# A change to a kernel

A Trainium2 kernel in Tile. Each change is traced through the code before it is run; then its result is given, and at the end why.

## The inputs

From the reference program:

~~~python
D_MODEL = 2048
BATCH = 1
SEQ = 128
DEPTH = 1
DEC_BATCH = 1
DEC_SEQ = 128
PAST_LEN = 128
GRID_W = 64
HEAD_DIM = 128
A_HEADS = 8
A_KV_HEADS = 2
A_GROUP = A_HEADS // A_KV_HEADS
A_WINDOW = 128
BLOCK = 128
B_HEADS = 8
NA_ROWS_MAX = 8
NA_COLS = 16
D_FF = 4 * D_MODEL
ROPE_THETA = 10000.0
EPS = 1e-6
NEG = -1e30
Q_BLOCK = 128
A_Q = A_HEADS * HEAD_DIM
A_KV = A_KV_HEADS * HEAD_DIM
B_QKV = B_HEADS * HEAD_DIM
SPLIT_POINTS = (A_Q, A_Q + A_KV, A_Q + 2 * A_KV, A_Q + 2 * A_KV + B_QKV,
                A_Q + 2 * A_KV + 2 * B_QKV, A_Q + 2 * A_KV + 3 * B_QKV,
                A_Q + 2 * A_KV + 3 * B_QKV + D_MODEL)
IN_WIDTH = A_Q + 2 * A_KV + 3 * B_QKV + 2 * D_MODEL
SCALE = HEAD_DIM ** -0.5
kernel_name = "hybrid_dit_window_gqa_natten_prefix_step"
_drawn_inputs = setup_inputs
def setup_inputs(seed: int = 0) -> dict:
    key = jax.random.key(seed)
    ks = jax.random.split(key, 24)
    f32 = jnp.float32
    def nrm(k, shape, scale):
        return jax.random.normal(k, shape, f32) * scale
    return {
        "x_prompt": nrm(ks[0], (BATCH, SEQ, D_MODEL), 1.0),
        "x_sample": nrm(ks[1], (DEC_BATCH, DEC_SEQ, D_MODEL), 1.0),
        "cache_a_k": nrm(ks[2], (DEC_BATCH, DEPTH, PAST_LEN, A_KV_HEADS, HEAD_DIM), 1.0),
        "cache_a_v": nrm(ks[3], (DEC_BATCH, DEPTH, PAST_LEN, A_KV_HEADS, HEAD_DIM), 1.0),
        "cache_b_k": nrm(ks[4], (DEC_BATCH, DEPTH, PAST_LEN, B_HEADS, HEAD_DIM), 1.0),
        "cache_b_v": nrm(ks[5], (DEC_BATCH, DEPTH, PAST_LEN, B_HEADS, HEAD_DIM), 1.0),
        "c": nrm(ks[6], (DEC_BATCH, D_MODEL), 1.0),
        "c_ctx": nrm(ks[7], (D_MODEL,), 1.0),
        "norm1_w": 1.0 + nrm(ks[8], (DEPTH, D_MODEL), 0.01),
        "norm2_w": 1.0 + nrm(ks[9], (DEPTH, D_MODEL), 0.01),
        "w_ada": nrm(ks[10], (DEPTH, D_MODEL, 6 * D_MODEL), D_MODEL ** -0.5),
        "b_ada": nrm(ks[11], (DEPTH, 6 * D_MODEL), 0.01),
        "w_in": nrm(ks[12], (DEPTH, D_MODEL, IN_WIDTH), D_MODEL ** -0.5),
        "q_norm_a": 1.0 + nrm(ks[13], (DEPTH, HEAD_DIM), 0.01),
        "k_norm_a": 1.0 + nrm(ks[14], (DEPTH, HEAD_DIM), 0.01),
        "q_norm_b": 1.0 + nrm(ks[15], (DEPTH, HEAD_DIM), 0.01),
        "k_norm_b": 1.0 + nrm(ks[16], (DEPTH, HEAD_DIM), 0.01),
        "sink_a": nrm(ks[17], (DEPTH, A_HEADS), 0.5),
        "rpb_b": nrm(ks[18], (DEPTH, B_HEADS, 2 * NA_ROWS_MAX - 1, 2 * NA_COLS - 1), 0.1),
        "w_br_a": nrm(ks[19], (DEPTH, A_Q, D_MODEL), A_Q ** -0.5),
        "w_br_b": nrm(ks[20], (DEPTH, B_QKV, D_MODEL), B_QKV ** -0.5),
        "w_out": nrm(ks[21], (DEPTH, D_MODEL, D_MODEL), D_MODEL ** -0.5),
        "w_up": nrm(ks[22], (DEPTH, D_MODEL, D_FF), D_MODEL ** -0.5),
        "w_down": nrm(ks[23], (DEPTH, D_FF, D_MODEL), D_FF ** -0.5),
    }
def setup_inputs(seed=0):
    import zlib
    import numpy as np
    out = dict(_drawn_inputs(seed))
    spreads = {}
    factors = {'cache_a_k': 2.736,
     'norm1_w': 6.395,
     'norm2_w': 32.191,
     'b_ada': 3.235,
     'q_norm_a': 8.0,
     'k_norm_a': 5.731,
     'q_norm_b': 8.0,
     'k_norm_b': 5.521,
     'sink_a': 8.0,
     'rpb_b': 8.0,
     'cache_a_v': 8.0,
     'cache_b_k': 8.0,
     'cache_b_v': 8.0}
    for name, (base, spread) in spreads.items():
        noise = np.random.default_rng([zlib.crc32(name.encode()), seed]).standard_normal(out[name].shape)
        drawn = base * np.exp(spread * noise) if base else spread * noise
        out[name] = __import__('jax').numpy.asarray(drawn.astype(out[name].dtype))
    for name, factor in factors.items():
        out[name] = (out[name] * factor).astype(out[name].dtype)
    return out
~~~

## The kernel

This version passes the check below.

~~~python
from contextlib import ExitStack
import numpy as np
import concourse.bass as bass
import concourse.tile as tile
from concourse import mybir
from concourse._compat import with_exitstack
from concourse.masks import make_identity
F32 = mybir.dt.float32
F32R = mybir.dt.float32r
BF16 = mybir.dt.bfloat16
AF = mybir.ActivationFunctionType
OP = mybir.AluOpType
AX = mybir.AxisListType
P = 128
D = 2048
KC = D // P
HD = 128
NH = 8
GRID_W = 64
NA_COLS = 16
DFF = 8192
EPS = 1e-6
NEG = -1e30
SCALE = HD ** -0.5
GEN = 48
JOB_GAP = 5
JOB_AT = (0, 1, 3, 6, 8)
POST_AT = {("kvA", 0): -3, ("qA", 0): 0, ("qA", 1): 3, ("kB", 0): 6, ("qB", 0): 9, ("kB", 1): 13, ("qB", 1): 17}
LA = 4
T_AT = (4, 4)
PREP_IN = (4, 6)
LA_OUT = {3: 3, 4: 2, 5: 2, 6: 2, 7: 2, 8: 2}
RL = 4
G1_AT, G1_GAP = 12, 5
SS_AT, SS_GAP = 2, 3.2
PIECES = [[2 * i, 2 * i + 1] for i in range(8)]
G2_GAP = 6
CHUNKS = [2, 2, 2, 2, 4, 4]
ADA_AT = [None, 3, 12, 20, 26, 31, 40, 48]
XS_AT = {1: 6, 2: 16, 3: 34}
COL = {"qA": 0, "kvA": 1024, "qB": 1536, "kB": 2560, "vB": 3584, "gA": 4608, "gB": 6656}
@with_exitstack
def tile_hybrid_step(ctx: ExitStack, tc: tile.TileContext, a):
    nc = tc.nc
    ctx.enter_context(tc.manual_schedule())
    cp = ctx.enter_context(tc.tile_pool(name="consts", bufs=1))
    gp = ctx.enter_context(tc.tile_pool(name="gen", bufs=GEN))
    sp = ctx.enter_context(tc.tile_pool(name="small", bufs=6))
    pacc = ctx.enter_context(tc.tile_pool(name="pacc", bufs=4, space=bass.MemoryType.PSUM))
    paux = ctx.enter_context(tc.tile_pool(name="paux", bufs=4, space=bass.MemoryType.PSUM))
    act, dve, pe, pool, sync = nc.scalar, nc.vector, nc.tensor, nc.gpsimd, nc.sync
    def G(name, dt=F32):
        return gp.tile([P, 1024], dt, name=name, tag="g")
    def SM(n, name):
        return sp.tile([P, 32], F32, name=name, tag="s", bufs=14)[:, :n]
    def bank(name, pool_=None):
        return (pool_ or paux).tile([P, 512], F32, name=name, tag="b")
    def copy(out, in_):
        act.activation(out, in_, AF.Copy)
    def split(hi, lo, full):
        copy(hi, full)
        dve.tensor_tensor(lo, full, hi.bitcast(F32), op=OP.subtract)
    cols = cp.tile([P, 160], F32, name="cols")
    act.dma_start(cols, a["cols"])
    xnT = [G(f"xnT{g}").rearrange("p (k s t) -> p k s t", k=4, s=2) for g in range(4)]
    for g in range(4):
        sync.dma_start(xnT[g].rearrange("p k s t -> p (k s t)"), a["xT"][g])
    baT = cols[:, 32:128].rearrange("p (a k) -> p a k", k=KC)
    nwT = cols[:, 128:160].rearrange("p (a k) -> p a k", k=KC)
    wm = G("wm", BF16)[:, 0:512]
    dve.memset(wm, 0.0)
    def warm(n):
        ps = bank("ps_warm")
        for _ in range(n):
            pe.matmul(ps, wm[:, 0:P], wm, start=True, stop=True)
    onef = cp.tile([P, P], F32, name="onef")
    dve.memset(onef, 1.0)
    pw = cp.tile([P, 64], F32, name="pw")
    pool.memset(pw, -0.5)
    cpad = cp.tile([P, KC, 32], F32, name="cpad")
    pool.memset(cpad, 0.0)
    ident = cp.tile([P, P], F32, name="ident")
    make_identity(nc, ident)
    first = SM(1, "first")
    act.activation(first, pw[:, 0:1], AF.Sigmoid)
    def rsqrt(out, in_, add):
        n = in_.shape[-1]
        t = SM(n, "rs")
        pool.tensor_scalar(t, in_, add, None, op0=OP.add)
        pool.tensor_tensor(out, t, pw[:, :n], op=OP.pow)
    ones = cp.tile([P, P], F32R, name="ones")
    dve.tensor_copy(ones, onef)
    warm(10)
    ps_ss = bank("ps_ss")
    def square_x(g, eng):
        sq = G("sq")
        full = xnT[g].rearrange("p k s t -> p (k s t)")
        for e, c in eng:
            if e == "A":
                act.activation(sq[:, c], full[:, c], AF.Square)
            else:
                dve.tensor_tensor(sq[:, c], full[:, c], full[:, c], op=OP.mult)
        for i in range(8):
            pe.matmul(ps_ss[:, i % 2:i % 2 + 1], sq[:, P * i:P * i + P], onef[:, 0:1], start=g == 0 and i == 0,
                      stop=g == 3 and i == 7)
    lo_, hi_ = slice(0, 512), slice(512, 1024)
    square_x(0, [("A", lo_), ("D", hi_)])
    warm(2)
    sg = SM(32, "sg")
    act.activation(sg, cols[:, 0:32], AF.Sigmoid)
    dve.tensor_tensor(cpad[:, :, 0:2].rearrange("p k s -> p s k"),
                      cols[:, 0:32].rearrange("p (s k) -> p s k", s=2),
                      sg.rearrange("p (s k) -> p s k", s=2), op=OP.mult)
    for g in range(1, 4):
        square_x(g, [("A", lo_), ("D", hi_)])
    r = SM(2, "r")
    dve.tensor_scalar(r, ps_ss[:, 0:2], 1.0 / D, EPS, op0=OP.mult, op1=OP.add)
    pool.tensor_tensor(r, r, pw[:, 0:2], op=OP.pow)
    rD, rB = cp.tile([P, 2, P], F32, name="rD"), cp.tile([P, 256], F32, name="rB")
    ps_r = bank("ps_r")[:, 0:256]
    for s in range(2):
        dve.tensor_scalar(rD[:, s, :], ident, r[:, s:s + 1], None, op0=OP.mult)
    pe.matmul(ps_r, onef, rD.rearrange("p s t -> p (s t)"), start=True, stop=True)
    copy(rB, ps_r)
    def x_scale(g, k0=0, k1=4):
        v = xnT[g][:, k0:k1].rearrange("p k s t -> p k (s t)")
        dve.tensor_tensor(v, v, rB.unsqueeze(1).to_broadcast([P, k1 - k0, 256]), op=OP.mult)
    def wsrc(w, k0, c0):
        return w[k0 // 2, c0 // 512]
    wsteps = []
    cal = {}
    def at(i, fn):
        cal.setdefault(i, []).append(fn)
    pre = {}
    loads = []
    def load_at(i, fn):
        loads.append((i, len(loads), fn))
    def add_step(src, mm, key, half=0):
        st = {"half": half, "mm": mm, "key": key, "i": len(wsteps)}
        wsteps.append(st)
        def load():
            st["raw"] = G("raw")
            sync.dma_start(st["raw"], src)
        load_at(st["i"] - LA, load)
    def add_w(w, k0, c0, mm, key):
        for half in range(2):
            add_step(wsrc(w, k0 + 2 * half, c0), mm, key, half)
    def prep_hi(st):
        st["hi"] = G("wH", F32R)
        copy(st["hi"], st["raw"])
    def prep_lo(st, k):
        if k == 0:
            st["lo"] = G("wL", F32R)
        c = slice(512 * k, 512 * k + 512)
        dve.tensor_tensor(st["lo"][:, c], st["raw"][:, c], st["hi"].bitcast(F32)[:, c], op=OP.subtract)
    def prep(st):
        if "hi" not in st:
            prep_hi(st)
        if "lo" not in st:
            st["lo"] = G("wL", F32R)
            dve.tensor_tensor(st["lo"], st["raw"], st["hi"].bitcast(F32), op=OP.subtract)
        st.pop("raw")
        st["hl"] = tuple(st.pop(n).rearrange("p (k n) -> p k n", k=2) for n in ("hi", "lo"))
    prep_next = [0]
    def prep_to(end):
        while prep_next[0] < min(len(wsteps), end):
            prep(wsteps[prep_next[0]])
            prep_next[0] += 1
    la_at = {}
    def run():
        loads.sort(key=lambda x: x[:2])
        for st in wsteps:
            while loads and loads[0][0] <= st["i"] + RL:
                loads.pop(0)[2]()
            for j in sorted(j for j in pre if j <= st["i"]):
                for fn in pre.pop(j):
                    fn()
            prep_to(st["i"] + la_at.get(st["i"], LA) + 1)
            st["mm"](st)
            st["hl"] = None
            for fn in cal.pop(st["i"], []):
                fn()
    def mm3(acc, stat, st, first, last, order=(0, 1)):
        wh, wl = st["hl"]
        for k in range(2):
            kk = 2 * st["half"] + k
            for tb in order:
                sh, sl = stat(kk, tb)
                f, l = first and k == 0, last and k == 1
                pe.matmul(acc[tb], sh, wh[:, k, :], start=f, stop=False)
                pe.matmul(acc[tb], sh, wl[:, k, :], start=False, stop=False)
                pe.matmul(acc[tb], sl, wh[:, k, :], start=False, stop=l)
    def ada_load(box, part, c0, kq):
        for i in range(2):
            box[kq, i] = G("araw").rearrange("p (k n) -> p k n", k=2)
            sync.dma_start(box[kq, i].rearrange("p k n -> p (k n)"), a["w_gate"][part // 3, 2 * kq + i, c0 // 512])
    def pair_load(box, nsub, fb):
        for q in range(4):
            box[fb, q] = G("araw")
            sync.dma_start(box[fb, q], a["w_pair"][nsub, fb][:, 1024 * q:1024 * q + 1024])
    def pair_mm(box, j, fb):
        if j == 0:
            box["ps"] = bank("ps_ada")
        for q in range(4):
            raw = box.pop((fb, q)).rearrange("p (k n) -> p k n", k=4)
            for k in range(4):
                pe.matmul(box["ps"][32 * k:32 * k + 32, 256 * j:256 * j + 256], cpad[:, 4 * q + k, :], raw[:, k, :],
                          start=j == 0 and q == 0, stop=j == 1 and q == 3, tile_position=(0, 32 * k))
    def ada_evac(box, n=512):
        box["S"] = sp.tile([P, 512], F32, name="S", tag="S", bufs=2)
        copy(box["S"][:, 0:n], box.pop("ps")[:, 0:n])
    mod = {}
    def ada_cols(box, nsub, k0, nk):
        if nsub not in mod:
            mod[nsub] = (cp.tile([P, KC, 2], F32, name=f"shT{nsub}"), cp.tile([P, KC, 2], F32, name=f"scT{nsub}"))
        shT, scT = mod[nsub]
        ps = bank("ps_sel")
        for i in range(2 * nk):
            pe.transpose(ps[:, i * P:(i + 1) * P], box["S"][:, i * P:(i + 1) * P], ident)
        ks = slice(k0, k0 + nk)
        t = SM(4 * nk, "t")
        dve.tensor_reduce(t.rearrange("p (i m) -> p i m", m=2),
                          ps[:, 0:2 * nk * P].rearrange("p (i j m) -> p i m j", j=4, m=32)[:, :, 0:2, :],
                          axis=AX.X, op=OP.add)
        tv = t.rearrange("p (k w s) -> p w k s", w=2, s=2)
        for w, dst in ((1, scT), (0, shT)):
            b = baT[:, 3 * nsub + w, ks].unsqueeze(2).to_broadcast([P, nk, 2])
            dve.tensor_tensor(dst[:, ks, :], tv[:, w], b, op=OP.add)
        dve.scalar_tensor_tensor(scT[:, ks, :], scT[:, ks, :], 1.0,
                                 nwT[:, nsub, ks].unsqueeze(2).to_broadcast([P, nk, 2]), op0=OP.add, op1=OP.mult)
    hH, hL = [None] * 4, [None] * 4
    def make_h(k0, nk):
        shT, scT = mod[0]
        g = k0 // 4
        if k0 % 4 == 0:
            hH[g], hL[g] = (G(f"h{x}{g}", F32R).rearrange("p (k s t) -> p k s t", k=4, s=2) for x in "HL")
        for kk in range(k0, k0 + nk):
            for s in range(2):
                v = xnT[g][:, kk % 4, s, :]
                if s:
                    dve.tensor_scalar(v, v, scT[:, kk, s:s + 1], shT[:, kk, s:s + 1], op0=OP.mult, op1=OP.add)
                else:
                    act.activation(v, v, AF.Identity, scale=scT[:, kk, s:s + 1], bias=shT[:, kk, s:s + 1])
    def split_h(k0, nk):
        g, ks = k0 // 4, slice(k0 % 4, k0 % 4 + nk)
        split(hH[g][:, ks], hL[g][:, ks], xnT[g][:, ks])
    def h_stat(g):
        return lambda kk, tb: (hH[g][:, kk, tb, :], hL[g][:, kk, tb, :])
    w_in = a["w_in"]
    first_units = [("qA", 0), ("qA", 1), ("kvA", 0), ("qB", 0), ("qB", 1), ("kB", 0), ("kB", 1), ("vB", 0), ("vB", 1)]
    late_units = []
    nf = len(first_units)
    units = {}
    def start_steps(u, k0, nk):
        box = {}
        def mm(st, kt):
            if kt == 0:
                box["acc"] = [bank("acc", pacc) for _ in range(2)]
            acc = box["acc"]
            wh, wl = st["hl"]
            last = kt + 2 == nk
            for k in range(2):
                g, kg = divmod(k0 + kt + k, 4)
                for tb in range(2):
                    sh, sl = hH[g][:, kg, tb, :], hL[g][:, kg, tb, :]
                    pe.matmul(acc[tb], sh, wh[:, k, :], start=kt == 0 and k == 0, stop=False)
                    pe.matmul(acc[tb], sh, wl[:, k, :], start=False, stop=False)
                    pe.matmul(acc[tb], sl, wh[:, k, :], start=False, stop=last and k == 1)
            if not last:
                return
            if k0 == 0:
                units[u] = G(f"u_{u[0]}{u[1]}").rearrange("p (s n) -> p s n", s=2)
            for tb in range(2):
                if k0 == 0:
                    copy(units[u][:, tb, :], acc[tb])
                else:
                    dve.tensor_tensor(units[u][:, tb, :], units[u][:, tb, :], acc[tb], op=OP.add)
            box.clear()
        for kt in range(0, nk, 2):
            add_step(wsrc(w_in, k0 + kt, COL[u[0]] + 512 * u[1]), lambda st, kt=kt: mm(st, kt), u)
    def pre_at(i, fn):
        pre.setdefault(i, []).append(fn)
    def mod_pair(f):
        box, k0 = {}, 2 * f
        if f == 0:
            for j in range(2):
                pair_load(box, 0, j)
            for fn in [lambda: pair_mm(box, 0, 0), lambda: pair_mm(box, 1, 1), lambda: x_scale(0, 0, 2),
                       lambda: ada_evac(box), lambda: prep_hi(wsteps[0]), lambda: ada_cols(box, 0, 0, 2),
                       lambda: make_h(0, 2), lambda: prep_lo(wsteps[0], 0), lambda: split_h(0, 2),
                       lambda: prep_lo(wsteps[0], 1), lambda: x_scale(0, 2, 4)]:
                pre_at(0, fn)
            return
        i = ADA_AT[f]
        for j in range(2):
            load_at(i, lambda j=j: pair_load(box, 0, k0 + j))
            at(i, lambda j=j: pair_mm(box, j, k0 + j))
        at(i, lambda: ada_evac(box))
        at(i + 1, lambda: ada_cols(box, 0, k0, 2))
        at(i + 2, lambda: make_h(k0, 2))
        at(i + 3, lambda: split_h(k0, 2))
    for f in range(8):
        mod_pair(f)
    for g, i in XS_AT.items():
        at(i, lambda g=g: x_scale(g))
    k0 = 0
    for nk in CHUNKS:
        for u in first_units:
            start_steps(u, k0, nk)
        k0 += nk
    def unit(w, c0, ktiles, stat, evac, key, order="both"):
        box = {}
        n = len(ktiles)
        for j, k0 in enumerate(ktiles):
            def mm(st, j=j):
                if j == 0 and st["half"] == 0:
                    box["acc"] = [bank("acc", pacc) for _ in range(2)]
                mm3(box["acc"], stat(j), st, j == 0 and st["half"] == 0, j == n - 1 and st["half"] == 1)
                if j == n - 1 and st["half"] == 1:
                    evac(box["acc"])
            add_w(w, k0, c0, mm, key)
    def unit_raw(u):
        def evac(acc):
            units[u] = G(f"u_{u[0]}{u[1]}").rearrange("p (s n) -> p s n", s=2)
            for tb in range(2):
                copy(units[u][:, tb, :], acc[tb])
        return evac
    for u in late_units:
        unit(w_in, COL[u[0]] + 512 * u[1], [0, 4, 8, 12], h_stat, unit_raw(u), u)
    gates = {}
    sig_from = [10 ** 9]
    def unit_gate(u):
        def evac(acc):
            gates[u] = G(f"g_{u[0]}{u[1]}").rearrange("p (s n) -> p s n", s=2)
            for tb in range(2):
                act.activation(gates[u][:, tb, :], acc[tb], AF.Sigmoid if u in direct else AF.Copy)
        return evac
    direct = {("gA", 2), ("gA", 3)}
    for u in [("gB", n) for n in range(4)] + [("gA", n) for n in range(4)]:
        unit(w_in, COL[u[0]] + 512 * u[1], [0, 4, 8, 12], h_stat, unit_gate(u), u)
    def end_of(key):
        return max(st["i"] for st in wsteps if st["key"] == key)
    K2 = {}
    def load_consts():
        K2["rc"] = cp.tile([P, 2, 4, 32], F32, name="rope")
        sync.dma_start(K2["rc"].rearrange("p a b c -> p (a b c)"), a["rope"])
        wb = cp.tile([P, 4, HD], F32, name="wb")
        for n, name in enumerate(("q_norm_a", "k_norm_a", "q_norm_b", "k_norm_b")):
            sync.dma_start(wb[:, n, :], a[name][0].partition_broadcast(P))
        dve.tensor_scalar(wb, wb, float(HD) ** 0.5, None, op0=OP.mult)
        K2["wb"] = {"qA": wb[:, 0, :], "kvA": wb[:, 1, :], "qB": wb[:, 2, :], "kB": wb[:, 3, :]}
        sk = cp.tile([P, 2, NH], F32, name="sink")
        sync.dma_start(sk[:, 0, :], a["sink_a"][0].partition_broadcast(P))
        dve.tensor_scalar(sk[:, 1, :], sk[:, 0, :], -1.0, None, op0=OP.mult)
        K2["sink"], K2["nsink"] = sk[:, 0, :], sk[:, 1, :]
        ca = G("cacheA").rearrange("p (a h d) -> p a h d", a=4, h=2)
        sync.dma_start(ca[:, 0], a["cache_a_kT"])
        sync.dma_start(ca[:, 1], a["cache_a_v"][0, 0])
        kT, cbv = (G(n).rearrange("p (h d) -> p h d", h=NH) for n in ("kTcB", "cbv"))
        sync.dma_start(kT, a["cache_b_kT"])
        sync.dma_start(cbv, a["cache_b_v"][0, 0])
        K2["ca"], K2["kTcA"], K2["kTcB"], K2["cbv"] = ca, ca[:, 0], kT, cbv
    def load_bias():
        bias = G("bias").rearrange("p (h r c) -> p h r c", h=NH, r=2)
        sync.dma_start(bias.rearrange("p h r c -> p (h r c)"), a["rpb_qk"])
        for r in range(2):
            q = slice(r * GRID_W, (r + 1) * GRID_W)
            for r2 in range(2):
                n = GRID_W - NA_COLS
                v = bias[q, :, r2, 0:n]
                pool.affine_select(v, v, [[0, NH], [1, n]], OP.is_ge, NEG, base=NA_COLS // 2, channel_multiplier=-1)
                v = bias[q, :, r2, NA_COLS:]
                pool.affine_select(v, v, [[0, NH], [-1, n]], OP.is_ge, NEG, base=NA_COLS // 2 - 1 - NA_COLS,
                                   channel_multiplier=1)
        K2["bias"] = bias.rearrange("p h r c -> p h (r c)")
    s0 = len([st for st in wsteps if st["key"] in first_units])
    load_at(s0 - nf - 8, load_consts)
    load_at(s0 - nf - 6, load_bias)
    T = {}
    qk = {}
    def qk_stat(u, nh):
        raw = units[u]
        sq = G("sq").rearrange("p (s h d) -> p s h d", s=2, d=HD)[:, :, 0:nh, :]
        for s in range(2):
            act.activation(sq[:, s].rearrange("p h d -> p (h d)"), raw[:, s, 0:nh * HD], AF.Square)
        ssq, r = SM(2 * nh, "ssq"), SM(2 * nh, "rq")
        dve.tensor_reduce(ssq.rearrange("p (s h) -> p s h", s=2), sq, axis=AX.X, op=OP.add)
        rsqrt(r, ssq, HD * EPS)
        qk[u] = sq, r
    def qk_apply(u, nh):
        name, raw = u[0], units[u]
        x4 = raw.rearrange("p s (h d) -> p s h d", d=HD)[:, :, 0:nh, :]
        sq, r = qk.pop(u)
        w = K2["wb"][name]
        for s in range(2):
            for h in range(nh):
                dve.scalar_tensor_tensor(x4[:, s, h, :], x4[:, s, h, :], r[:, s * nh + h:s * nh + h + 1], w,
                                         op0=OP.mult, op1=OP.mult)
        if name in ("qA", "kvA"):
            rc = K2["rc"]
            y = x4[:, 1].rearrange("p h (b c) -> p h b c", c=32)
            t2 = sq[:, 0].rearrange("p h (b c) -> p h b c", c=32)
            for h in range(nh):
                dve.tensor_tensor(t2[:, h, 0::2, :], y[:, h, 1::2, :], rc[:, 1, 0::2, :], op=OP.mult)
                dve.tensor_tensor(t2[:, h, 1::2, :], y[:, h, 0::2, :], rc[:, 1, 1::2, :], op=OP.mult)
            cosb = rc[:, 0].rearrange("p b c -> p (b c)").unsqueeze(1).to_broadcast([P, nh, HD])
            dve.tensor_tensor(x4[:, 1], x4[:, 1], cosb, op=OP.mult)
            dve.tensor_tensor(x4[:, 1], x4[:, 1], sq[:, 0], op=OP.add)
        if name == "kvA":
            pool.dma_start(a["new_a_k"][0, 0].rearrange("t h d -> t (h d)"), raw[:, 0, 0:256])
            pool.dma_start(a["new_a_v"][0, 0].rearrange("t h d -> t (h d)"), raw[:, 0, 256:512])
        if name == "kB":
            pool.dma_start(a["new_b_k"][0, 0, :, 4 * u[1]:4 * u[1] + 4, :].rearrange("t h d -> t (h d)"), raw[:, 0, :])
    def qk_T(u, nh):
        x4 = units[u].rearrange("p s (h d) -> p s h d", d=HD)
        t = G(f"T_{u[0]}{u[1]}").rearrange("p (s h d) -> p s h d", s=2, d=HD)
        for s in range(2):
            ps = bank("ps_qT")
            for h in range(nh):
                pe.transpose(ps[:, h * P:(h + 1) * P], x4[:, s, h, :], ident)
            copy(t[:, s, 0:nh, :].rearrange("p h d -> p (h d)"), ps[:, 0:nh * P])
        T[u] = t
    def v_out(u):
        pool.dma_start(a["new_b_v"][0, 0, :, 4 * u[1]:4 * u[1] + 4, :].rearrange("t h d -> t (h d)"), units[u][:, 0, :])
    e0 = end_of(("vB", 1))
    post_at = {u: e0 + i for u, i in POST_AT.items()}
    for u, i in post_at.items():
        nh = 2 if u[0] == "kvA" else 4
        assert i >= end_of(u)
        at(i, lambda u=u, nh=nh: qk_stat(u, nh))
        at(i + 2, lambda u=u, nh=nh: qk_apply(u, nh))
        at(i + 5, lambda u=u, nh=nh: qk_T(u, nh))
    for n in range(2):
        at(end_of(("vB", n)), lambda n=n: v_out(("vB", n)))
    oH, oL = {}, {}
    def att_job(mix, s, g):
        st = {}
        nb = 1 + s
        nk = P * nb
        def kT(h, b):
            if mix == "A":
                return T["kvA", 0][:, s, g, :] if b == 0 else K2["kTcA"][:, g, :]
            return T["kB", g][:, s, h, :] if b == 0 else K2["kTcB"][:, 4 * g + h, :]
        def v(h, b):
            if mix == "A":
                return units["kvA", 0][:, s, 256 + g * P:256 + (g + 1) * P] if b == 0 else K2["ca"][:, 1, g, :]
            return units["vB", g][:, s, h * P:(h + 1) * P] if b == 0 else K2["cbv"][:, 4 * g + h, :]
        def scores():
            q = T["q" + mix, g]
            st["S"] = []
            for i in range(nb):
                st["S"].append(bank("ps_S"))
            hb = 4 // nb
            for h in range(4):
                for b in range(nb):
                    o = ((h % hb) * nb + b) * P
                    pe.matmul(st["S"][h // hb][:, o:o + P], q[:, s, h, :], kT(h, b), start=True, stop=True)
        def softmax():
            hb = 4 // nb
            prob = st["P"] = G("prob").rearrange("p (h k) -> p h k", h=4)
            mx, nm, den = SM(4, "mx"), SM(4, "nm"), SM(4, "den")
            sv = [x.rearrange("p (h k) -> p h k", h=hb) for x in st["S"]]
            if mix == "B" and s == 1:
                for i in range(nb):
                    hs = slice(i * hb, (i + 1) * hb)
                    dve.scalar_tensor_tensor(prob[:, hs, 0:P], sv[i][:, :, 0:P], SCALE,
                                             K2["bias"][:, 4 * g + i * hb:4 * g + (i + 1) * hb, :], op0=OP.mult, op1=OP.add)
                    act.activation(prob[:, hs, P:2 * P], sv[i][:, :, P:2 * P], AF.Copy, scale=SCALE)
                dve.tensor_reduce(mx, prob[:, :, 0:nk], axis=AX.X, op=OP.max)
                dve.tensor_scalar(nm, mx, -1.0, None, op0=OP.mult)
                for h in range(4):
                    act.activation(prob[:, h, 0:nk], prob[:, h, 0:nk], AF.Exp, bias=nm[:, h:h + 1], accum_out=den[:, h:h + 1])
            else:
                for i in range(nb):
                    dve.tensor_reduce(mx[:, i * hb:(i + 1) * hb], sv[i], axis=AX.X, op=OP.max)
                if mix == "A":
                    dve.scalar_tensor_tensor(nm, mx, -SCALE, K2["nsink"][:, 4 * g:4 * g + 4], op0=OP.mult, op1=OP.min)
                else:
                    dve.tensor_scalar(nm, mx, -SCALE, None, op0=OP.mult)
                for h in range(4):
                    act.activation(prob[:, h, 0:nk], sv[h // hb][:, h % hb, :], AF.Exp, bias=nm[:, h:h + 1], scale=SCALE,
                                   accum_out=den[:, h:h + 1])
            st["den"] = den
            if mix == "A":
                st["es"] = es = SM(4, "es")
                dve.tensor_tensor(es, nm, K2["sink"][:, 4 * g:4 * g + 4], op=OP.add)
                act.activation(es, es, AF.Exp)
        def normalise():
            den, prob = st["den"], st["P"]
            if mix == "A":
                dve.tensor_tensor(den, den, st["es"], op=OP.add)
            rd = SM(4, "rd")
            dve.reciprocal(rd, den)
            for h in range(4):
                dve.tensor_scalar(prob[:, h, 0:nk], prob[:, h, 0:nk], rd[:, h:h + 1], None, op0=OP.mult)
        def probs_T():
            st["PT"] = G("probT").rearrange("p (b h q) -> p b h q", b=2, h=4)
            for b in range(nb):
                ps = bank("ps_PT")
                for h in range(4):
                    pe.transpose(ps[:, h * P:(h + 1) * P], st["P"][:, h, b * P:(b + 1) * P], ident)
                copy(st["PT"][:, b].rearrange("p h q -> p (h q)"), ps)
        def values():
            ps = bank("ps_o")
            if mix == "A":
                for b in range(nb):
                    pe.matmul(ps, v(0, b), st["PT"][:, b].rearrange("p h q -> p (h q)"), start=b == 0, stop=b == nb - 1)
            else:
                for h in range(4):
                    for b in range(nb):
                        pe.matmul(ps[:, h * P:(h + 1) * P], v(h, b), st["PT"][:, b, h, :], start=b == 0, stop=b == nb - 1)
            if (mix, g) not in oH:
                oH[mix, g], oL[mix, g] = (G(f"o{x}{mix}{g}", F32R).rearrange("p (h s q) -> p h s q", h=4, s=2) for x in "HL")
            psv = ps.rearrange("p (h q) -> p h q", h=4)
            copy(oH[mix, g][:, :, s, :], psv)
            dve.tensor_tensor(oL[mix, g][:, :, s, :], psv, oH[mix, g][:, :, s, :].bitcast(F32), op=OP.subtract)
        return scores, softmax, normalise, probs_T, values
    t = 0
    for mix, s, g in [("A", 0, 0), ("A", 1, 0), ("A", 0, 1), ("A", 1, 1), ("B", 0, 0), ("B", 1, 0), ("B", 0, 1), ("B", 1, 1)]:
        need = [post_at["kvA", 0] + 6, post_at["qA", g] + 6] if mix == "A" else [
            post_at["kB", g] + 6, post_at["qB", g] + 6, end_of(("vB", g)) + 1]
        t = max([t + JOB_GAP] + need)
        for i, f in zip(JOB_AT, att_job(mix, s, g)):
            at(t + i, f)
    att_end = t + JOB_AT[-1]
    def sigmoids():
        for u in gates:
            if u not in direct:
                t = gates[u].rearrange("p s n -> p (s n)")
                act.activation(t, t, AF.Sigmoid)
    sig_at = end_of(("gA", 1)) + 2
    assert att_end < sig_at, (att_end, sig_at)
    at(sig_at, sigmoids)
    mH, mL = [None] * 4, [None] * 4
    mt = {}
    def tT(src, hi, lo):
        for s in range(2):
            ps = bank("ps_T")
            for k in range(4):
                pe.transpose(ps[:, k * P:(k + 1) * P], src[:, s, k * P:(k + 1) * P], ident)
            psv = ps.rearrange("p (k t) -> p k t", k=4)
            copy(hi[:, :, s, :], psv)
            dve.tensor_tensor(lo[:, :, s, :], psv, hi[:, :, s, :].bitcast(F32), op=OP.subtract)
    def HL(name):
        return [G(name + x, F32R).rearrange("p (k s t) -> p k s t", k=4, s=2) for x in "HL"]
    def br_unit(n):
        def evac_a(acc):
            for s in range(2):
                dve.tensor_tensor(gates["gA", n][:, s, :], gates["gA", n][:, s, :], acc[s], op=OP.mult)
        def evac_b(acc):
            gb = gates.pop(("gB", n))
            ga = gates.pop(("gA", n))
            for s in range(2):
                dve.tensor_tensor(gb[:, s, :], gb[:, s, :], acc[s], op=OP.mult)
                dve.tensor_tensor(ga[:, s, :], ga[:, s, :], gb[:, s, :], op=OP.add)
            mt[n] = ga
        def stat(mix):
            return lambda j: (lambda kk, tb: (oH[mix, j][:, kk, tb, :], oL[mix, j][:, kk, tb, :]))
        unit(a["w_br_a"], 512 * n, [0, 4], stat("A"), evac_a, ("ya", n))
        unit(a["w_br_b"], 512 * n, [0, 4], stat("B"), evac_b, ("yb", n))
        def trans():
            mH[n], mL[n] = HL(f"m{n}")
            tT(mt.pop(n), mH[n], mL[n])
        at(end_of(("yb", n)) + 2, trans)
    br0 = len(wsteps)
    for n in range(4):
        br_unit(n)
    x1 = {}
    gbc = {}
    xin = [a["x_prompt"][0], a["x_sample"][0]]
    def load_x(n):
        x1[n] = G(f"x1_{n}").rearrange("p (s n) -> p s n", s=2)
        for s in range(2):
            sync.dma_start(x1[n][:, s, :], xin[s][:, n * 512:(n + 1) * 512])
    ssq2 = cp.tile([P, 2, 4], F32, name="ssq2")
    def resid(which, acc, n, s):
        t = sp.tile([P, 512], F32, name="t", tag="S", bufs=2)
        dve.tensor_tensor(t, gbc[which, n][:, s, :], acc, op=OP.mult)
        dve.tensor_tensor(x1[n][:, s, :], x1[n][:, s, :], t, op=OP.add)
    def square_sum(n, s):
        t = sp.tile([P, 512], F32, name="t", tag="S", bufs=2)
        act.activation(t, x1[n][:, s, :], AF.Square, accum_out=ssq2[:, s, n:n + 1])
    def m_stat(j):
        return lambda kk, tb: (mH[j][:, kk, tb, :], mL[j][:, kk, tb, :])
    for n in range(4):
        at(br0 + 8 * n, lambda n=n: load_x(n))
    h2 = {}
    def out_unit(n):
        def evac(acc):
            for s in range(2):
                resid("g1", acc[s], n, s)
                square_sum(n, s)
        unit(a["w_out"], 512 * n, [0, 4, 8, 12], m_stat, evac, ("out", n))
    def split_unit(w, c0, stat, evac_s, key, mid):
        box = {"hl": []}
        tiles = [{} for _ in range(4)]
        def pass_s(s, at_k):
            for j in range(8):
                st = box["hl"][j]
                for k in range(2):
                    kk = 2 * (j % 2) + k
                    sh, sl = stat(j // 2)(kk, s)
                    pe.matmul(box["acc"][s], sh, st[0][:, k, :], start=j == 0 and k == 0, stop=False)
                    pe.matmul(box["acc"][s], sh, st[1][:, k, :], start=False, stop=False)
                    pe.matmul(box["acc"][s], sl, st[0][:, k, :], start=False, stop=j == 7 and k == 1)
                for fn in at_k.get(j, []):
                    fn()
            evac_s(box["acc"][s], s)
        for j in range(4):
            def mm(st, j=j):
                jj = 2 * j + st["half"]
                if jj == 0:
                    box["acc"] = [bank("acc", pacc) for _ in range(2)]
                box["hl"].append(st["hl"])
                stt = st["hl"]
                for k in range(2):
                    kk = 2 * st["half"] + k
                    sh, sl = stat(j)(kk, 0)
                    pe.matmul(box["acc"][0], sh, stt[0][:, k, :], start=jj == 0 and k == 0, stop=False)
                    pe.matmul(box["acc"][0], sh, stt[1][:, k, :], start=False, stop=False)
                    pe.matmul(box["acc"][0], sl, stt[0][:, k, :], start=False, stop=jj == 7 and k == 1)
                for fn in mid.get((0, jj), []):
                    fn()
                if jj == 7:
                    evac_s(box["acc"][0], 0)
                    pass_s(1, {i: mid.get((1, i), []) for i in range(8)})
                    box.clear()
            add_w(w, 4 * j, c0, mm, key)
    for n in range(3):
        out_unit(n)
    h2f, h2H, h2L = {}, {}, {}
    def norm2(s):
        sst, ms, r = SM(1, "ss"), SM(1, "ms"), SM(1, "r")
        dve.tensor_reduce(sst, ssq2[:, s, :], axis=AX.X, op=OP.add)
        dve.tensor_scalar(ms, sst, 1.0 / D, None, op0=OP.mult)
        rsqrt(r, ms, EPS)
        prep_to(end_of(("out", 3)) + 1 + PREP_IN[s])
        for n in range(4):
            if n not in h2f:
                h2f[n] = G(f"h2f{n}").rearrange("p (s n) -> p s n", s=2)
            if n % 2:
                act.activation(h2f[n][:, s, :], x1[n][:, s, :], AF.Copy, scale=r)
            else:
                dve.tensor_scalar(h2f[n][:, s, :], x1[n][:, s, :], r, None, op0=OP.mult)
    def norm2_T(s, g):
        shT, scT = mod[1]
        if g not in h2H:
            h2H[g], h2L[g] = HL(f"h2{g}")
        ps = bank("ps_h2")
        for k in range(4):
            pe.transpose(ps[:, k * P:(k + 1) * P], h2f[g][:, s, k * P:(k + 1) * P], ident)
        full = h2f[g][:, s, :].rearrange("p (k t) -> p k t", k=4)
        for k in range(4):
            kk = 4 * g + k
            if g % 2:
                dve.tensor_scalar(full[:, k, :], ps[:, k * P:(k + 1) * P], scT[:, kk, s:s + 1], shT[:, kk, s:s + 1],
                                  op0=OP.mult, op1=OP.add)
            else:
                act.activation(full[:, k, :], ps[:, k * P:(k + 1) * P], AF.Identity,
                               scale=scT[:, kk, s:s + 1], bias=shT[:, kk, s:s + 1])
    def norm2_split(s, g):
        split(h2H[g][:, :, s, :], h2L[g][:, :, s, :], h2f[g][:, s, :].rearrange("p (k t) -> p k t", k=4))
    def norm2_at(p, s):
        T, S = (lambda g: lambda: norm2_T(s, g)), (lambda g: lambda: norm2_split(s, g))
        j = T_AT[s]
        return {(p, j): [T(0), T(1), S(0)], (p, j + 1): [T(2), T(3), S(1)], (p, j + 2): [S(2), S(3)]}
    def evac_out3(acc, s):
        resid("g1", acc, 3, s)
        square_sum(3, s)
        norm2(s)
    split_unit(a["w_out"], 512 * 3, m_stat, evac_out3, ("out", 3), norm2_at(1, 0))
    aH, aL = {}, {}
    up_r = {}
    def h2_stat(j):
        return lambda kk, tb: (h2H[j][:, kk, tb, :], h2L[j][:, kk, tb, :])
    def up_evac(n, acc, s):
        if n not in up_r:
            up_r[n] = G(f"up{n}").rearrange("p (s n) -> p s n", s=2)
        act.activation(up_r[n][:, s, :], acc, AF.Relu)
        act.activation(up_r[n][:, s, :], up_r[n][:, s, :], AF.Square)
    def up_T(n):
        aH[n], aL[n] = HL(f"a{n}")
        tT(up_r.pop(n), aH[n], aL[n])
    def up_unit(n):
        w, c0 = a["w_up"], 512 * n
        if n == 0:
            split_unit(w, c0, h2_stat, lambda acc, s: up_evac(0, acc, s), ("up", 0), norm2_at(0, 1))
        else:
            unit(w, c0, [0, 4, 8, 12], h2_stat,
                 lambda acc: [up_evac(n, acc[s], s) for s in range(2)], ("up", n))
        at(end_of(("up", n)) + 2, lambda: up_T(n))
    def last_unit(w, c0, ktiles, stat, evac_s, key):
        box = {"hl": {}}
        n = 2 * len(ktiles)
        def mms(q, tb):
            wh, wl = box["hl"][q]
            for k in range(2):
                sh, sl = stat(q // 2)(2 * (q % 2) + k, tb)
                pe.matmul(box["acc"][tb], sh, wh[:, k, :], start=q == 0 and k == 0, stop=False)
                pe.matmul(box["acc"][tb], sh, wl[:, k, :], start=False, stop=False)
                pe.matmul(box["acc"][tb], sl, wh[:, k, :], start=False, stop=q == n - 1 and k == 1)
        for j, k0 in enumerate(ktiles):
            def mm(st, j=j):
                q = 2 * j + st["half"]
                if q == 0:
                    box["acc"] = [bank("acc", pacc) for _ in range(2)]
                box["hl"][q] = st["hl"]
                mms(q, 0)
                if q < n - 2:
                    mms(q, 1)
                if q == n - 1:
                    evac_s(box["acc"], 0)
                    mms(q - 1, 1)
                    mms(q, 1)
                    evac_s(box["acc"], 1)
                    box.clear()
            add_w(w, k0, c0, mm, key)
    dsum = {}
    last = len(PIECES) - 1
    def gate_sum(n):
        d = dsum.pop(n)
        for s in range(2):
            dve.tensor_tensor(d[:, s, :], d[:, s, :], gbc["g2", n][:, s, :], op=OP.mult)
            dve.tensor_tensor(x1[n][:, s, :], x1[n][:, s, :], d[:, s, :], op=OP.add)
    def out_s(acc, n, s):
        resid("g2", acc[s], n, s)
        out = a["y_prompt"] if s == 0 else a["y_sample"]
        sync.dma_start(out[0][:, n * 512:(n + 1) * 512], x1[n][:, s, :])
    def down_unit(p, n):
        def evac(acc):
            if p == 0:
                dsum[n] = G(f"dsum{n}").rearrange("p (s n) -> p s n", s=2)
            for s in range(2):
                if p == last:
                    out_s(acc, n, s)
                elif p == 0:
                    copy(dsum[n][:, s, :], acc[s])
                else:
                    dve.tensor_tensor(dsum[n][:, s, :], dsum[n][:, s, :], acc[s], op=OP.add)
        def stat(j):
            return lambda kk, tb: (aH[PIECES[p][j]][:, kk, tb, :], aL[PIECES[p][j]][:, kk, tb, :])
        if p == last and n == 3:
            last_unit(a["w_down"], 512 * n, [4 * j for j in PIECES[p]], stat, lambda acc, s: out_s(acc, n, s), ("down", p, n))
            return
        unit(a["w_down"], 512 * n, [4 * j for j in PIECES[p]], stat, evac, ("down", p, n))
        if p == last - 1:
            at(end_of(("down", p, n)) + 3, lambda: gate_sum(n))
    for n in PIECES[0]:
        up_unit(n)
    for p in range(len(PIECES)):
        nxt = PIECES[p + 1] if p + 1 < len(PIECES) else []
        for n in nxt[:1]:
            up_unit(n)
        for n in range(4):
            down_unit(p, n)
        for n in nxt[1:]:
            up_unit(n)
    def ex(i, fn):
        extra.setdefault(i, []).append(fn)
    extra = {}
    def spread(h, n):
        hi, lo = G("SH", F32R)[:, 0:512 * n], G("SL", F32R)[:, 0:512 * n]
        split(hi, lo, h)
        return hi, lo
    def gate_bc(which, n, box):
        gbc[which, n] = G(f"{which}_{n}").rearrange("p (s n) -> p s n", s=2)
        for s in range(2):
            ps = bank("ps_g")
            for i, t in enumerate(box["hl"]):
                pe.matmul(ps, ones, t[:, 512 * s:512 * s + 512], start=i == 0, stop=i == 1)
            copy(gbc[which, n][:, s, :], ps)
    def gate_init(box, part, n):
        box["acc"] = G("gacc").rearrange("p (s n) -> p s n", s=2)
        pool.memset(box["acc"], 0.0)
        for s in range(2):
            pool.dma_start(box["acc"][0:1, s, :], a["b_ada"][:, part * D + n * 512:part * D + (n + 1) * 512])
    def gate_dve(box, kq, half):
        raw = box.pop((kq, half))
        for j in range(2):
            for s in range(2):
                dve.scalar_tensor_tensor(box["acc"][:, s, :], raw[:, j, :], cpad[:, 4 * kq + 2 * half + j, s:s + 1],
                                         box["acc"][:, s, :], op0=OP.mult, op1=OP.add)
    def sched_gate(which, part, i0, gap):
        for n in range(4):
            box = {}
            ex(i0 + 4 * n * gap - 2, lambda box=box, n=n: gate_init(box, part, n))
            for kq in range(4):
                i = i0 + (4 * n + kq) * gap
                load_at(i, lambda box=box, n=n, kq=kq: ada_load(box, part, 512 * n, kq))
                ex(i, lambda box=box, kq=kq: gate_dve(box, kq, 0))
                ex(i + gap // 2, lambda box=box, kq=kq: gate_dve(box, kq, 1))
            ex(i + gap // 2, lambda box=box: box.update(hl=spread(box.pop("acc").rearrange("p s n -> p (s n)"), 2)))
            ex(i + gap // 2 + 4, lambda n=n, box=box: gate_bc(which, n, box))
        return i + gap // 2 + 4
    end = sched_gate("g1", 2, s0 + G1_AT, G1_GAP)
    assert end <= br0 + 32, (end, br0)
    for c in range(8):
        box = {}
        for j in range(2):
            i = s0 + SS_AT + int((4 * c + 2 * j) * SS_GAP)
            load_at(i, lambda box=box, c=c, j=j: pair_load(box, 1, 2 * c + j))
            ex(i, lambda box=box, c=c, j=j: pair_mm(box, j, 2 * c + j))
        ex(i, lambda box=box: ada_evac(box))
        ex(i + 1, lambda box=box, c=c: ada_cols(box, 1, 2 * c, 2))
    assert i + 1 <= end_of(("out", 2)), (i, end_of(("out", 2)))
    end = sched_gate("g2", 5, end_of(("up", 2)), G2_GAP)
    assert end <= end_of(("down", len(PIECES) - 2, 3))
    e = end_of(("out", 3))
    for i, v in LA_OUT.items():
        la_at[e + i] = v
    for i, fns in extra.items():
        cal[i] = fns + cal.get(i, [])
    run()
    assert not cal and not pre, (sorted(cal), sorted(pre))
_INS = ["x_prompt", "x_sample", "cache_a_k", "cache_a_v", "cache_b_k", "cache_b_v", "c", "c_ctx", "norm1_w", "norm2_w",
        "w_ada", "b_ada", "w_in", "q_norm_a", "k_norm_a", "q_norm_b", "k_norm_b", "sink_a", "rpb_b", "w_br_a", "w_br_b",
        "w_out", "w_up", "w_down"]
_OUTS = [("y_prompt", (1, 128, 2048)), ("y_sample", (1, 128, 2048)), ("new_a_k", (1, 1, 128, 2, 128)),
         ("new_a_v", (1, 1, 128, 2, 128)), ("new_b_k", (1, 1, 128, 8, 128)), ("new_b_v", (1, 1, 128, 8, 128))]
def _rope_table():
    n = HD // 4
    pos = np.arange(128)
    inv = np.float32(10000.0) ** (-np.arange(n, dtype=np.float32) / np.float32(n))
    out = np.zeros((128, 2, 4, n), np.float32)
    for i, p in enumerate((pos // GRID_W, pos % GRID_W)):
        ang = p.astype(np.float32)[:, None] * inv
        out[:, 0, 2 * i] = out[:, 0, 2 * i + 1] = np.cos(ang)
        out[:, 1, 2 * i], out[:, 1, 2 * i + 1] = -np.sin(ang), np.sin(ang)
    return out.reshape(128, 2 * HD)
def _layout(x):
    def tiles(w, n=512):
        k, m = w.shape
        return w.reshape(k // 256, 2, P, m // n, n).transpose(0, 3, 2, 1, 4).reshape(k // 256, m // n, P, 2 * n)
    out = {n: x[n] for n in ("x_prompt", "x_sample", "b_ada", "q_norm_a", "k_norm_a", "q_norm_b", "k_norm_b", "sink_a",
                             "cache_a_v", "cache_b_v")}
    for n in ("w_in", "w_br_a", "w_br_b", "w_out", "w_up", "w_down"):
        out[n] = tiles(x[n][0])
    out["xT"] = np.stack([x["x_prompt"][0], x["x_sample"][0]]).reshape(2, P, 4, 4, P).transpose(2, 4, 3, 0, 1).reshape(4, P, 1024)
    rows = np.concatenate([x["c_ctx"], x["c"][0], x["b_ada"][0], x["norm1_w"][0], x["norm2_w"][0]])
    out["cols"] = rows.reshape(160, P).T
    ada = x["w_ada"][0]
    out["w_gate"] = np.stack([tiles(ada[:, p * D:(p + 1) * D]) for p in (2, 5)])
    pairs = []
    for p in (0, 3):
        w = ada[:, p * D:(p + 2) * D].reshape(KC, P, 2, KC, P)
        pairs.append(w.transpose(3, 1, 0, 2, 4).reshape(KC, P, KC * 2 * P))
    out["w_pair"] = np.stack(pairs)
    out["cache_a_kT"] = x["cache_a_k"][0, 0].transpose(2, 1, 0)
    out["cache_b_kT"] = x["cache_b_k"][0, 0].transpose(2, 1, 0)
    q, k = np.arange(P)[:, None], np.arange(P)[None, :]
    rpb = x["rpb_b"][0]
    dr = k // GRID_W - q // GRID_W + rpb.shape[1] // 2
    dc = np.clip(k % GRID_W - q % GRID_W + rpb.shape[2] // 2, 0, rpb.shape[2] - 1)
    out["rpb_qk"] = rpb[:, dr, dc].transpose(1, 0, 2).reshape(P, NH * P)
    return {n: np.ascontiguousarray(v) for n, v in out.items()}
def kernel(**inputs):
    import concourse.bacc as bacc
    from concourse.bass_utils import run_bass_kernel_spmd
    nc = bacc.Bacc("TRN2", target_bir_lowering=False, num_devices=1)
    arrays, aps = {}, {}
    given = _layout({n: np.asarray(inputs[n]) for n in _INS})
    given["rope"] = _rope_table()
    for n, v in given.items():
        arrays[f"in_{n}"] = v
        aps[n] = nc.dram_tensor(f"in_{n}", v.shape, mybir.dt.from_np(v.dtype), kind="ExternalInput").ap()
    for n, shape in _OUTS:
        aps[n] = nc.dram_tensor(f"out_{n}", shape, F32, kind="ExternalOutput").ap()
    with tile.TileContext(nc) as tc:
        tile_hybrid_step(tc, aps)
    r = run_bass_kernel_spmd(nc, [arrays], core_ids=[0])
    return tuple(r.results[0][f"out_{n}"] for n, _ in _OUTS)
~~~

## The check

Each version is built for the chip and then run in the instruction-level simulator with its race detector on. The run must end, and the outputs must be finite and agree with the reference within bounds. A version can fail by a data race, a semaphore race, a deadlock, NaN or inf, wrong values, a read of memory that it has not written, or a refusal by the build. The simulator fills memory that was never written with NaN and refuses most reads of bytes that still belong to an earlier tile. Tile gives a tile its slot at its first write; tiles of one tag take their slots in the order in which the code first writes them, while other ready work may be reordered; a deadlock over slots is found when the kernel is built.

## Change 1, to the kernel above

~~~diff
--- before.py
+++ after.py
@@ -32,7 +32,8 @@
 LA_OUT = {3: 3, 4: 2, 5: 2, 6: 2, 7: 2, 8: 2}
 RL = 4
 G1_AT, G1_GAP = 12, 5
-SS_AT, SS_GAP = 2, 3.2
+SS_AT, SS_GAP = 2, 6.4
+FB_DVE, DOT_AT, DOT_GAP = 8, 56, 8
 PIECES = [[2 * i, 2 * i + 1] for i in range(8)]
 G2_GAP = 6
 CHUNKS = [2, 2, 2, 2, 4, 4]
@@ -211,8 +212,6 @@
         copy(box["S"][:, 0:n], box.pop("ps")[:, 0:n])
     mod = {}
     def ada_cols(box, nsub, k0, nk):
-        if nsub not in mod:
-            mod[nsub] = (cp.tile([P, KC, 2], F32, name=f"shT{nsub}"), cp.tile([P, KC, 2], F32, name=f"scT{nsub}"))
         shT, scT = mod[nsub]
         ps = bank("ps_sel")
         for i in range(2 * nk):
@@ -228,6 +227,8 @@
             dve.tensor_tensor(dst[:, ks, :], tv[:, w], b, op=OP.add)
         dve.scalar_tensor_tensor(scT[:, ks, :], scT[:, ks, :], 1.0,
                                  nwT[:, nsub, ks].unsqueeze(2).to_broadcast([P, nk, 2]), op0=OP.add, op1=OP.mult)
+    for n in range(2):
+        mod[n] = (cp.tile([P, KC, 2], F32, name=f"shT{n}"), cp.tile([P, KC, 2], F32, name=f"scT{n}"))
     hH, hL = [None] * 4, [None] * 4
     def make_h(k0, nk):
         shT, scT = mod[0]
@@ -794,7 +795,43 @@
         return i + gap // 2 + 4
     end = sched_gate("g1", 2, s0 + G1_AT, G1_GAP)
     assert end <= br0 + 32, (end, br0)
-    for c in range(8):
+    cB = {}
+    def load_cond():
+        for s in range(2):
+            for h in range(2):
+                cB[s, h] = G(f"cB{s}{h}")
+                sync.dma_start(cB[s, h], a["crow"][s:s + 1, 1024 * h:1024 * h + 1024].partition_broadcast(P))
+    def silu_cond(s, h):
+        t = G("sgB")
+        act.activation(t, cB[s, h], AF.Sigmoid)
+        dve.tensor_tensor(cB[s, h], cB[s, h], t, op=OP.mult)
+    def dot_load(box, fb, w):
+        for h in range(2):
+            box[w, h] = G("aT")
+            sync.dma_start(box[w, h], a["w_adaT"][w, fb - FB_DVE, h])
+    def dot(box, fb, w, s):
+        dst = mod[1][w][:, fb, s:s + 1]
+        for h in range(2):
+            raw = box[w, h]
+            out = raw if s else G("junk")
+            dve.tensor_tensor_reduce(out, raw, cB[s, h], 1.0, dst if h else baT[:, 3 + w, fb:fb + 1], OP.mult, OP.add, dst)
+    def dot_end():
+        scT = mod[1][1][:, FB_DVE:KC, :]
+        nw = nwT[:, 1, FB_DVE:KC].unsqueeze(2).to_broadcast([P, KC - FB_DVE, 2])
+        dve.scalar_tensor_tensor(scT, scT, 1.0, nw, op0=OP.add, op1=OP.mult)
+    load_at(DOT_AT - 8, load_cond)
+    for q in range(4):
+        ex(DOT_AT - 5 + q, lambda q=q: silu_cond(*divmod(q, 2)))
+    for n, fb in enumerate(range(FB_DVE, KC)):
+        box = {}
+        for w in range(2):
+            i = DOT_AT + (2 * n + w) * DOT_GAP
+            load_at(i, lambda box=box, fb=fb, w=w: dot_load(box, fb, w))
+            for s in range(2):
+                ex(i + s * DOT_GAP // 2, lambda box=box, fb=fb, w=w, s=s: dot(box, fb, w, s))
+    ex(i + DOT_GAP, dot_end)
+    assert i + DOT_GAP <= end_of(("out", 2)), (i, end_of(("out", 2)))
+    for c in range(FB_DVE // 2):
         box = {}
         for j in range(2):
             i = s0 + SS_AT + int((4 * c + 2 * j) * SS_GAP)
@@ -845,6 +882,9 @@
         w = ada[:, p * D:(p + 2) * D].reshape(KC, P, 2, KC, P)
         pairs.append(w.transpose(3, 1, 0, 2, 4).reshape(KC, P, KC * 2 * P))
     out["w_pair"] = np.stack(pairs)
+    f0 = FB_DVE * P
+    out["w_adaT"] = np.stack([ada[:, p * D + f0:(p + 1) * D].reshape(2, 1024, KC - FB_DVE, P).transpose(2, 0, 3, 1) for p in (3, 4)])
+    out["crow"] = np.stack([x["c_ctx"], x["c"][0]])
     out["cache_a_kT"] = x["cache_a_k"][0, 0].transpose(2, 1, 0)
     out["cache_b_kT"] = x["cache_b_k"][0, 0].transpose(2, 1, 0)
     q, k = np.arange(P)[:, None], np.arange(P)[None, :]
~~~

### Trace

1. The hunks in order.
 - Constants: `SS_GAP` goes from 3.2 to 6.4; `FB_DVE, DOT_AT, DOT_GAP = 8, 56, 8` are new.
 - `mod` tiles: their creation moves out of `ada_cols`; same shapes, `consts` pool.
 - Dot block: `cB` (4), `sgB`, `aT` (2 per load) and `junk`, all tag "g" of 48 slots; the two `mod[1]` tiles are written in columns 8..15; the pair loop shrinks to c = 0..3.
 - `_layout`: new DRAM inputs `w_adaT` and `crow`.

2. Layout. `ada[:, p*D+f0:(p+1)*D]` is [2048,1024]; reshaped (2,1024,8,128) and transposed (2,0,3,1) it is [8,2,128,1024]. `a["w_adaT"][w, fb - FB_DVE, h]` is therefore [128 outputs, 1024 inputs]. Part 3 is w=0 (shift) and part 4 is w=1 (scale), matching `mod[1] = (shT, scT)` and `baT[:, 3 + w]`. `crow` rows are c_ctx, c, the order of `cols`. Values agree.

3. Is each dot initialised? h=0 starts from `baT[:, 3 + w, fb:fb + 1]`; h=1 starts from `dst`, written by h=0 on the same engine, with Tile adding the wait. With s=0 the product goes to `junk`; with s=1 it overwrites `raw` after its last other use. `dot_end` applies (1+sc)*nw once, at 176+8 = 184; out unit 2 ends at step 191 (136 + 4*8 branch steps = 168, plus 24). Columns 0..7 still come from `ada_cols`, c = 0..3, last at 74+89+1 = 164. Closed.

4. Is `cB` ready? `load_at(48)` is emitted at step 44, `silu_cond` runs at 51..54, the first dot at 56. The broadcast source is a [1,1024] slice, where the passing code broadcasts 1-D rows. The printed lines do not show whether `partition_broadcast` keeps the unit dimension; no verdict is rested on it. Operands of the dot are SBUF fp32 on VectorE, starting at partition 0, so quadrants match.

5. Slots of tag "g". Does the extra traffic fit 48? Weights at step i: raw is loaded for i+8, prep reaches i+4. Before a step's loads there are 4 raws and 4 hi/lo pairs, 12 tiles; with the new raw 13, with new hi and lo 15, before the old raw is freed. s0 = 72, br0 = 136. Attention jobs start at 77, 82, 87, 92, 97, 102, 107, 112.

6. Old version at step 89, other tiles: units 5, T 4, K2 4, gates 2, h 8, o 2, prob and PT 2, acc 1, araw 2, pair load for 93: 4. That is 34, and 34 + 15 = 49. The passing code exceeds 48 by one in program order. This resolves: the matmuls of step 89 use tiles already written, run ahead on the tensor queue and free a hi/lo pair. So a total just above 48 is no deadlock by itself; what matters is what can be freed without the blocked writes.

7. New version, steps 82 to 100. At 82 the pair load for 86 (74 + int(12.8)) meets 32 others: 36 + 15 = 51, three frees needed; step 82's matmuls give two, the kB0 transposes one. At 100, `aT` of 96 and 104 overlap (load at i-4, s=1 dot at i+4): 41 + 15 = 56, eight needed. Step 100's matmuls give 2, job 3's values free PT, the kvA unit and `ca` (3), steps 101 and 102 give 4. Nine, enough.

8. Step 108 before its loads. Units vB0, vB1: 2. T for kB1, qB1: 2. kT, cbv, bias: 3. Gates gB0..gB3: 4. hH/hL: 8. o for A0, A1, B0: 6. Job 5's prob (written at 103, transposed at 108): 1. acc: 1, araw for 109: 2, g1 gbc 0: 1. cB: 4. aT of 104, whose s=1 dot is in step 108's calendar: 2. Sum 36; with 12 weights exactly 48.

9. Loads with key 112 at step 108: raw 116, two `aT` (56 + 7*8 = 112), four pair tiles (74 + int(38.4) = 112), then hi and lo of step 112. Nine first writes in tag order, with no slot free. In the old code at this step there were no cB or aT tiles, 6 fewer before the loads.

10. What can be freed without them? On the tensor queue: matmuls of 108 free 2; job 5's `probs_T` transposes free prob, 1 (two PSUM banks beside job 6's scores bank, three of four); matmuls of 109 and 110 free 4. That makes 7. The next tensor work, at calendar 110, is job 5's `values()`, which reads `st["PT"]`. PT is a "g" tile whose first write follows hi and lo of 112 in tag order, so matmuls of 111 stand behind a blocked instruction.

11. With 7 frees, raw, both `aT` and all four pair tiles get slots. hi of 112 needs an eighth. Could VectorE free one? `dot(..., s=1)` for 104 would free its two `aT`, and `gate_dve` an araw, but both come in the code after `prep_lo`'s subtract for step 112, which waits for hi. ScalarE's next instruction is the copy into hi itself. Pair tiles for 112 are read at calendar 112, behind `values()`. The GpSimd and sync queues hold no last reader of the 48.

12. So if the engines keep the order written, as `tc.manual_schedule()` suggests, ScalarE waits for a slot, VectorE waits for ScalarE, and the tensor queue waits for PT: a cycle. If ready work behind a blocked instruction may move up on VectorE, the step-108 dot would release two slots and the cycle opens. The printed lines do not show how far the manual schedule permits this.

13. Weighing. Arithmetic, initialisation and layout are sound. The strongest fault is slot pressure at step 108: nine new tiles with seven releasable slots, against an overshoot of one in the passing code at step 89. The second risk is the broadcast's shape. The forecast is a deadlock over the "g" slots found at build, with a pass as the alternative if VectorE work is reordered.

Verdict before the run: it deadlocks (chance of passing: 37 in 100).

### Result

The version deadlocked.

~~~text
DeadlockException: Deadlock detected!
Tile ps_S_2813 (needed by I-2818, InstMatmult from kernel.py::458) is waiting for a slot of tag 'b' of pool 'paux' (bufs=4); all of that tag's slots are held by ps_S_2812, ps_ada_2494, ps_qT_2792, ps_qT_2798.
Tile T_kB0_2791 (needed by I-2797, InstActivation from kernel.py::60) is waiting for a slot of tag 'g' of pool 'gen' (bufs=48); all of that tag's slots are held by T_kvA0_2449, T_qA0_2562, T_qA1_2677, aT_2540, aT_2542, araw_2701, araw_2703, araw_2763, araw_2765, araw_2767, araw_2769, bias_1937, cB00_1670, cB01_1672, cB10_1674, cB11_1676, cacheA_1878, cbv_1882, g_gB0_2674, gacc_2787, hH0_274, hH1_748, hH2_1209, hH3_1624, hL0_275, hL1_749, hL2_1210, hL3_1625, kTcB_1881, prob_2643, raw_2656, raw_2699, raw_2743, raw_2761, u_kB1_503, u_kvA0_362, u_qB0_385, u_qB1_443, u_vB0_529, u_vB1_568, wH_2658,  [cut]
If the tiles on a line above must be live at the same time, raise bufs= for their tag or give some of them another tag.
  line 908, in kernel: with tile.TileContext(nc) as tc:
~~~

## Trying a fix

`ps_S_2813`, the second scores bank of job 1 at step 82, waits for a "b" slot; `ps_S_2812`, `ps_ada_2494` and two `ps_qT` hold the four. The `ps_qT` banks are freed by the copies into `T_kB0_2791`, which waits for tag "g" (its list is cut), while the matmuls that would free weights likely stand behind the scores. `SS_GAP = 6.4` set this off: `ps_ada` opens at 74 and closes at 86, formerly at 80. The dots add four `cB` and two `aT`. A repair must close `ps_ada` earlier and take dot tiles out of attention, step 108 included. Restoring 3.2 for the four pairs repeats the passing timing to 118. The dots fit once `hH`/`hL` are dead, from 136; `consts` has almost no room for `cB`.

~~~diff
--- before.py
+++ after.py
@@ -33,6 +33,6 @@
 RL = 4
 G1_AT, G1_GAP = 12, 5
-SS_AT, SS_GAP = 2, 6.4
-FB_DVE, DOT_AT, DOT_GAP = 8, 56, 8
+SS_AT, SS_GAP = 2, 3.2
+FB_DVE, DOT_AT, DOT_GAP = 8, 142, 3
 PIECES = [[2 * i, 2 * i + 1] for i in range(8)]
 G2_GAP = 6
@@ -820,5 +820,5 @@
         nw = nwT[:, 1, FB_DVE:KC].unsqueeze(2).to_broadcast([P, KC - FB_DVE, 2])
         dve.scalar_tensor_tensor(scT, scT, 1.0, nw, op0=OP.add, op1=OP.mult)
-    load_at(DOT_AT - 8, load_cond)
+    load_at(DOT_AT - 2, load_cond)
     for q in range(4):
         ex(DOT_AT - 5 + q, lambda q=q: silu_cond(*divmod(q, 2)))
@@ -827,7 +827,7 @@
         for w in range(2):
             i = DOT_AT + (2 * n + w) * DOT_GAP
-            load_at(i, lambda box=box, fb=fb, w=w: dot_load(box, fb, w))
+            load_at(i + 2, lambda box=box, fb=fb, w=w: dot_load(box, fb, w))
             for s in range(2):
-                ex(i + s * DOT_GAP // 2, lambda box=box, fb=fb, w=w, s=s: dot(box, fb, w, s))
+                ex(i, lambda box=box, fb=fb, w=w, s=s: dot(box, fb, w, s))
     ex(i + DOT_GAP, dot_end)
     assert i + DOT_GAP <= end_of(("out", 2)), (i, end_of(("out", 2)))
~~~

Up to step 135 no dot tile exists and the pairs keep their passing times. From 136 the tightest steps, near 153 to 160, hold about 26 other tiles, 15 weight tiles, four `cB` and two `aT`: 47 of 48. The last dot is at 187 and `dot_end` at 190, inside the bound of 191. The dots use no PSUM. What remains is a miscount of one or two, or a fault in the values of `tensor_tensor_reduce` or the broadcast that the deadlock hid. Chance of passing: 77 in 100.

The patched version passed the check.

The run confirms that the patched version passes the check; it was not run on a chip. It does not show which hunk is needed. "A repair must close `ps_ada` earlier and take dot tiles out" is too strong: by the count, without the six dot tiles `T_kB0` finds a slot at 82. The patch cures the fault for the check, keeps the dots, and gives up their overlap with attention and the wider pair spacing.

## Why change 1 failed

A bank that is evacuated is free only once its evacuation has run, and an evacuation that is the first write of its output tile needs a slot for it. By the code, `gacc` is written first in step 82's calendar and takes the slot that `T_kB0` would need. The matmuls of step 83 would free two weight tiles, but on the tensor queue they stand behind the scores that wait for a bank, so neither tag gives way. Before the change no dot tile was live there and `ps_ada` had closed two steps earlier, so both tags had room.

On a chip. The build stops while the instructions are being ordered, so no program exists and nothing reaches a chip.

The trace in hindsight. The forecast was right. The outcome and the `cB`/`aT` pressure on "g" were reached, but at the wrong place.

Step 7 looked at step 82 and stopped at "three frees needed; step 82's matmuls give two, the kB0 transposes one". The same calendar also writes `gacc` and then `T_kB0`. The slot freed by `u_kB0` is already one of those three, so by the code's count `gacc` takes the slot that the raw tile of step 86 leaves after its split, and `T_kB0` finds none.

Step 7's 41 at step 100 is 40 by recount, since one of the two `araw` tiles of position 99 has its last reader in step 99. Seven frees are then needed, and its "enough" stands.

Step 10 is false in "three of four": `ps_ada` is open from 99 to 112, so the count is four.

Step 11 names `prep_lo` for the subtract of step 112, but that subtract is in `prep`; `prep_lo` is called for step 0 only. The order that step 11 argues from is unchanged.

Step 13 is false in "the strongest fault is slot pressure at step 108": the build stopped at step 82's work.

Step 12's reordering doubt is settled for step 82: the dot at 84 did not come to the rescue. Step 4's broadcast doubt is settled for the check by the patched version, which keeps that line.

To carry over. When a change adds long-lived tiles to a shared tag or widens the gap between opening and emptying a PSUM bank, count both tags at every scheduled step through its whole calendar, including the tiles that evacuate other banks.
